# A change to a kernel

A Trainium2 kernel in raw Bass. Each change is traced through the code before it is run; then its result is given, and at the end why.

## The inputs

From the reference program:

~~~python
D_MODEL = 2048
BATCH = 1
SEQ = 256
DEPTH = 1
GRID_W = 64
CTX_LEN = 256
EPS = 1e-6
A_WIDTH = D_MODEL // 2
A_HEAD = 64
A_HEADS = A_WIDTH // A_HEAD
A_DECAY_RANK = 64
A_ICLR_RANK = 64
A_LN_EPS = 64e-5
B_WIDTH = D_MODEL // 2
B_HEADS = 4
B_KEY = B_WIDTH // 2
B_DK = B_KEY // B_HEADS
B_DV = B_WIDTH // B_HEADS
B_GATE_RANK = 16
B_GATE_NORM = 16.0
B_CHUNK = 64
IN_SIZES = (3 * A_WIDTH, A_WIDTH, 2 * A_DECAY_RANK, 2 * A_ICLR_RANK,
            B_KEY, B_KEY, B_WIDTH, B_WIDTH, 2 * B_GATE_RANK, D_MODEL, D_MODEL)
P_IN = 3 * A_WIDTH + A_WIDTH + 2 * A_DECAY_RANK + 2 * A_ICLR_RANK + 2 * B_KEY + 2 * B_WIDTH + 2 * B_GATE_RANK + 2 * D_MODEL
_first_inputs = first_inputs
_narrow_inputs = first_inputs
DEPTH_2 = 2
HEAD_DIM = 128
ROPE_THETA = 10000.0
NORM_EPS = 1e-6
A_HEADS_2 = 8
A_WIDTH_2 = A_HEADS_2 * HEAD_DIM
DIL_CONFIGS = ((128, 1), (512, 4), (2048, 16))
B_VDIM = 2 * HEAD_DIM
B_WIDTH_2 = B_HEADS * B_VDIM
Q_BLOCK = 128
C_HEADS = D_MODEL // HEAD_DIM
def setup_inputs(seed=0):
    out = dict(first_inputs(seed))
    for name, value in second_inputs(seed + 1).items():
        if name != "x":
            out[name + "_2"] = value
    return out
def setup_inputs(seed=0):
    import zlib
    import numpy as np
    out = dict(_drawn_inputs(seed))
    spreads = {}
    factors = {'norm_ab_2': 4.393, 'subln_ab_2': 8.0, 'norm_c_2': 8.0, 'final_norm_2': 2.84}
    for name, (base, spread) in spreads.items():
        noise = np.random.default_rng([zlib.crc32(name.encode()), seed]).standard_normal(out[name].shape)
        drawn = base * np.exp(spread * noise) if base else spread * noise
        out[name] = __import__('jax').numpy.asarray(drawn.astype(out[name].dtype))
    for name, factor in factors.items():
        out[name] = (out[name] * factor).astype(out[name].dtype)
    return out
~~~

## The kernel

This version passes the check below. Parts that the changes do not touch are left out, as marked.

~~~python
import itertools
import math
from contextlib import ExitStack
import concourse.bass as bass
from concourse import mybir
F32 = mybir.dt.float32
F32R = mybir.dt.float32r
ALU = mybir.AluOpType
ACT = mybir.ActivationFunctionType
AX = mybir.AxisListType
P = 128
T = 256
KT = 16
# ... lines 14 to 17 left out
C = 64
# ... lines 19 to 26 left out
U_LORA, U_PAIR, U_GLA, U_MERGE, U_OUT, U_HEAD, U_DIFF = 4, 8, 12, 6, 2, 8, 16
# ... lines 28 to 35 left out
S_CAUS = S_OUT2 + U_OUT * KT
S_OUT3 = S_CAUS + U_HEAD * 16
# ... lines 38 to 52 left out
CN = {}
# ... lines 54 to 61 left out
def build(nc, stream, narrow, xT, par, pair_par, gk_w, consts, consts2, outT):
    ctx = ExitStack()
    with ctx:
        def sb(name, cols, dt=F32, parts=P):
            return ctx.enter_context(nc.sbuf_tensor(name, [parts, cols], dt))
        def sem(name):
            return ctx.enter_context(nc.semaphore(name))
# ... lines 69 to 75 left out
        ident = cns[:, CN["ident"]]
        meanw = cns[:, CN["mean"]]
        headw = cns[:, CN["head"]]
        small = sb("small", 128)
        mod = sb("mod", 96)
        gmul = sb("gmul", 2 * KT)
        ps = ctx.enter_context(nc.psum_tensor("ps", [P, 8, 512], F32))
        free, fresh = [], []
        class Count:
            def __init__(self, handle, base, per, trips):
                self.sem, self.base, self.end = handle, base, base + per * trips
            def wait(self, eng, value):
                eng.wait_ge(self.sem, value + self.base)
# ... lines 89 to 125 left out
        def split_hi(act, slot, s):
# ... lines 127 to 135 left out
            nc.scalar.activation(high, raw[slot], ACT.Copy).then_inc(hi_done, 1)
# ... lines 137 to 159 left out
        def mm_wide(pe, slot, s, bank, hl, k0, first, last, tile_ready=None):
# ... lines 161 to 173 left out
        both = slice(0, 2)
        work_stack = ctx.enter_context(ExitStack())
        NW = UK * NARROW
        with nc.sbuf_tensor("narrows", [P, 4, NW + P - NARROW], F32R) as narrows:
# ... lines 178 to 182 left out
        with nc.sbuf_tensor("before_keys", [P, KEYS_AT], F32), nc.sbuf_tensor("key_sums", [P, 2, 512], F32R) as key_sums:
            key_hi, key_lo = key_sums[:, 0], key_sums[:, 1]
        with nc.sbuf_tensor("before_sums", [P, SUMS_AT], F32), nc.sbuf_tensor("head_sums", [P, 2, T], F32R) as head_sums:
            sum_hi, sum_lo = head_sums[:, 0], head_sums[:, 1]
        early_parts = {}
        for s, at in EARLY_AT.items():
            with nc.sbuf_tensor(f"before_parts{s}", [P, at], F32), nc.sbuf_tensor(f"parts{s}", [P, 2, UK, P], F32R) as parts:
# ... lines 190 to 271 left out
        def act_cond(act):
# ... lines 273 to 275 left out
            nc.scalar.activation(small[:, 32:64], pv[:, PV["cond"]], ACT.Tanh, scale=0.5).then_inc(s_silu, 1)
        def dve_cond(dve):
# ... lines 278 to 286 left out
            nc.vector.tensor_scalar(small[:, 0:32], small[:, 32:64], 0.5, None, ALU.mult).then_inc(s_cond, 1)
# ... lines 288 to 334 left out
        def act_row(act, q):
# ... lines 336 to 338 left out
            nc.scalar.activation(row[:, q % 2, :], ps[:, 1 - q % 2, 0:P], ACT.Copy).then_inc(s_row, 1)
# ... lines 340 to 367 left out
        def act_narrow(act, n):
            act.wait_ge(nraw_in[n], 16)
            nc.scalar.activation(nhi[:, n, 0:NW], nraw[n], ACT.Copy).then_inc(nhi_done, 1)
        def act_mod(act):
# ... lines 372 to 378 left out
            nc.scalar.activation(part, ps[:, 7, :], ACT.Copy).then_inc(s_part, 1)
            act.wait_ge(s_comb, 1)
            act.wait_ge(s_ms, 1)
            nc.scalar.activation(rstd, ps[:, 5, :], ACT.Ln, bias=kst_e, scale=KT * P / 32).then_inc(s_root, 1)
# ... lines 383 to 444 left out
        def act_lora(act):
# ... lines 446 to 452 left out
            nc.scalar.activation(LWA[:, 1, :], ps[:, 3, :], ACT.Copy).then_inc(s_lcp, 1)
# ... lines 454 to 472 left out
        KA = area(1024).rearrange(dd, d=2)
        assert place[0] == KEYS_AT
        BE = area(1024).rearrange(dd, d=2)
        MB = area(1024).rearrange(dd, d=2)
        YY = area(1024).rearrange(dd, d=2)
        XT = area(1024).rearrange(dd, d=2)
# ... lines 479 to 483 left out
        tok1 = area(1024)
        tok2 = area(1024)
        BT = tok1.rearrange("p (d c f) -> p d c f", d=2, c=4)
        KTK = tok2.rearrange("p (d c f) -> p d c f", d=2, c=4)
        VT = area(512).rearrange("p (c f) -> p c f", c=4)
# ... lines 489 to 495 left out
        rc, vc = area(256), area(512)
# ... lines 497 to 504 left out
        kst_ = small[:, 64:68]
# ... lines 506 to 513 left out
        LEVELS = 5
# ... lines 515 to 522 left out
        R = counts("r", names, PAIRS)
# ... lines 524 to 533 left out
        def side(n):
            return slice(C * n, C * n + C)
# ... lines 536 to 594 left out
        def pe_lora_out(pe, j, a):
            apart(pe)
            for d in range(2):
                nc.tensor.matmul(ps[:, 6 + d, :], params[j % 2][side(d), PP_W2 + P * a:PP_W2 + P * a + P],
                                 LWA[side(d), a, :], start=True, stop=True).then_inc(R["lora_mm"].sem, 1)
        def head_sum(out, high, low):
            nc.tensor.matmul(out, headr, high, start=True, stop=False)
            return nc.tensor.matmul(out, headr, low, start=False, stop=True)
        def pe_knorm(pe, j):
# ... lines 604 to 607 left out
            head_sum(ps[:, 0, :], key_hi, key_lo).then_inc(R["nrm_mm"].sem, 1)
# ... lines 609 to 617 left out
        def pe_inverse(pe, i, feed):
            AL, RHO = turns[i % 2], halves[i % 2].rearrange(dd, d=2)
            X = turns[1 - i % 2].rearrange("p d t -> p (d t)")
            def fill(n):
                for _ in range(n):
                    next(feed, None)
# ... lines 624 to 637 left out
            def queries(h):
                for kind, vec in enumerate((BE, KA)):
                    for d in range(2):
                        for c in range(4):
                            o = ((d * 2 + kind) * 2 + c // 2) * C
                            ins = nc.tensor.matmul(ps[side(c % 2), 7, o:o + C], vec[side(h), d, chunk(c)],
                                                   RHO[side(h), d, chunk(c)], start=True, stop=True)
                ins.then_inc(R["prod_q"].sem, 1)
            def merged(lv, d):
                for h, a, e, b in cells():
                    o = (h * 2 + a) * H
                    ins = nc.tensor.matmul(ps[side(e), 2 + 2 * d + b, o:o + H], MB[side(b), d, cell(h, a, e)],
                                           halved(X[side(b), cell_x(d, h, a, e)], lv, d), start=True, stop=True)
                ins.then_inc(R["y_mm"].sem, 1)
            def merged_last():
                for h, a, e, b, d in itertools.product(range(2), repeat=5):
                    o, m, x = (h * 2 + a) * H, cell(h, a, e).start + H * (1 - d), cell_x(d, h, a, e).start + H * d
                    p = quarter(b, d)
                    ins = nc.tensor.matmul(ps[quarter(e, 1 - d), 2 + b, o:o + H], MB[p, d, m:m + H], X[p, x:x + H],
                                           start=True, stop=True)
                ins.then_inc(R["y_mm"].sem, 1)
            def grown(lv, d):
                for h, a, b, e in cells():
                    y = ((b * 2 + h) * 2 + a) * H
                    ins = nc.tensor.matmul(spaced(ps[side(b), 2 + 2 * d + e, :], lv)[:, :, h * 2 + a, :],
                                           XT[side(e), d, cell(h, a, b)],
                                           YY[side(e), d, y:y + H].rearrange("p (q m) -> p q m", m=1 << lv),
                                           start=True, stop=True)
                ins.then_inc(R["x_mm"].sem, 1)
            def grown_last():
                for h, a, b, e, d in itertools.product(range(2), repeat=5):
                    o, y = ((h * 2 + a) * 2 + b) * H, (h * 2 + a) * H
                    x = cell(h, a, b).start + H * (1 - d)
                    p = quarter(e, 1 - d)
# ... lines 672 to 681 stand in the diff
                    ins = nc.tensor.transpose(ps[:, 6, P * t:P * t + P], X[:, P * (t * 2 + d):P * (t * 2 + d) + P], ident)
                ins.then_inc(R["t_mm"].sem, 1)
            def turned(vec):
# ... lines 685 to 702 stand in the diff
                    turned(vc).then_inc(R["vt_mm"].sem, 1)
            def products(lv):
                if lv == 1:
                    R["bt_ok"].wait(pe, i * 2 + 1)
                    keys(0)
                elif lv == 2:
                    R["bt_ok"].wait(pe, i * 2 + 2)
                    keys(1)
                elif lv == 3:
                    R["kt_ok"].wait(pe, i * 2 + 1)
                    R["rho_ok"].wait(pe, i + 1)
                    queries(0)
                elif lv == 4:
                    R["kt_ok"].wait(pe, i * 2 + 2)
# ... lines 717 to 720 left out
            square(BE, AL, 2).then_inc(R["prod_b"].sem, 1)
            fill(1)
            apart(pe)
            square(AL, BE, 4).then_inc(R["prod_a"].sem, 1)
            fill(2)
            R["ka_ok"].wait(pe, i + 1)
            R["zc"].wait(pe, i + 1)
            if i:
                R["ml"].wait(pe, i)
                head_sum(ps[:, 0, 0:T], sum_hi, sum_lo).then_inc(R["mean_mm"].sem, 1)
            fill(2)
            R["ev_mb"].wait(pe, i * 2 + 2)
            apart(pe)
            for lv in range(1, LEVELS):
                for d in range(2):
                    if lv == 1:
                        R["ev_x"].wait(pe, i * 2 + d + 1)
# ... lines 738 to 754 stand in the diff
            fill(1)
# ... lines 756 to 769 stand in the diff
        def pe_scan(pe, i, feed):
            j = i + 1
            AL, RHO = turns[i % 2], halves[i % 2].rearrange(dd, d=2)
            def fill(n):
                for _ in range(n):
                    next(feed, None)
            def taken_in(q):
                for d, h, tile, b, a, e, cols in both_ways(q):
                    ins = nc.tensor.matmul(ps[side(e), 2 + h, 0:C], MK[side(b), d, cell(h, a, e)], VT[side(b), tile, side(h)],
# ... lines 779 to 781 left out
            R["vt_ok"].wait(pe, i + 1)
# ... lines 783 to 787 left out
            for q in range(8):
                old = ST[:, q % 2]
                if q:
# ... lines 791 to 793 left out
                    for d, h, tile, b, a, e, cols in both_ways(q):
                        ins = nc.tensor.matmul(ps[side(e), 2 + h, 0:C], AL[side(h), d, cols], old[side(h), d],
                                               start=False, stop=True, skip_group_check=True)
                    ins.then_inc(R["rhs_mm"].sem, 1)
                fill(fills[q][0])
# ... lines 799 to 880 left out
        def act_pad_k(act, j):
# ... lines 882 to 884 left out
            nc.scalar.activation(padk[:, 1:5, 1:65], image(key_bank(j)), ACT.Copy).then_inc(R["pad_k"].sem, 1)
            nc.scalar.activation(padc[:, 1:257], ps[:, key_bank(j), T:], ACT.Copy).then_inc(R["pad_k"].sem, 1)
        def act_pad_r(act, j):
# ... lines 888 to 890 left out
            nc.scalar.activation(padr[:, 1:5, 1:65], image(0), ACT.Copy).then_inc(R["pad_r"].sem, 1)
        def act_pad_v(act, j):
            act.wait_ge(unit_used, pair_unit(j, 6))
            R["conv_k"].wait(act, j * 12 + 12)
            nc.scalar.activation(padk[:, 1:5, 1:65], image(1), ACT.Copy).then_inc(R["pad_v"].sem, 1)
            nc.scalar.activation(padc[:, 1:257], ps[:, 1, T:], ACT.Copy).then_inc(R["pad_v"].sem, 1)
        def act_exp_neg(act, j):
            R["cw"].wait(act, j * 2 + 2)
            if j:
                R["kt_mm"].wait(act, 2 * j)
            nc.scalar.activation(KA, CW, ACT.Exp, scale=-1.0).then_inc(R["exps"].sem, 1)
# ... lines 902 to 904 left out
        def act_ksq(act, j):
# ... lines 906 to 910 left out
            nc.scalar.activation(key_hi, halves[j % 2], ACT.Copy).then_inc(R["ksh"].sem, 1)
        def act_ysum(act, i):
            R["out_mm"].wait(act, i + 1)
            nc.scalar.activation(ysum, ps[:, 6, 0:T], ACT.Copy).then_inc(R["ys1"].sem, 1)
        def act_square(act, i):
            R["dev_ok"].wait(act, i + 1)
            nc.scalar.activation(ytmp, ydev, ACT.Square, scale=0.125).then_inc(R["dsq"].sem, 1)
        def act_norm_ln(act, j):
            R["nrm_mm"].wait(act, j + 1)
            nc.scalar.activation(halves[j % 2], ps[:, 0, :], ACT.Ln, bias=kst_[:, 0:1]).then_inc(R["lnn"].sem, 1)
        def act_norm_exp(act, j):
            R["lnn"].wait(act, j + 1)
            nc.scalar.activation(halves[j % 2], halves[j % 2], ACT.Exp, scale=-0.5).then_inc(R["rsn"].sem, 1)
        def act_var_ln(act, i, bank=0):
            R["var_mm"].wait(act, i + 1)
            nc.scalar.activation(yrs, ps[:, bank, T:], ACT.Ln, bias=kst_[:, 1:2]).then_inc(R["lnv"].sem, 1)
        def act_var_exp(act, i):
# ... lines 928 to 942 stand in the diff
            R["z_ok"].wait(act, i)
            nc.scalar.activation(zt, ps[:, 0, 0:T], ACT.Copy).then_inc(R["zc"].sem, 1)
            if i:
                R["ys_ok"].wait(act, i)
                nc.scalar.activation(sum_hi, ysum, ACT.Copy).then_inc(R["mh"].sem, 1)
                act_hi(act, i + 1, 3)
                R["dev_ok"].wait(act, i)
                nc.scalar.activation(sum_hi, ydev, ACT.Square, scale=0.125).then_inc(R["vh"].sem, 1)
# ... lines 951 to 954 left out
            turned(1, 0)
            turned(1, 1)
# ... lines 957 to 962 left out
            turned(2, 0)
            turned(2, 1)
            R["bon_ok"].wait(act, i + 1)
            nc.scalar.activation(sum_hi, bon, ACT.Copy).then_inc(R["bh"].sem, 1)
            token_beta(1)
            turned(3, 0)
            turned(3, 1)
# ... lines 970 to 975 left out
                act.dma_start(gkw_all[0:32, :], gk_w.rearrange("r d n -> r (d n)")).then_inc(G["gw_in"].sem, 16)
            token_key(0)
            act_hi(act, i + 1, 4)
            turned(4, 0)
            turned(4, 1)
            token_key(1)
            R["zc"].wait(act, i + 1)
            nc.scalar.activation(zs, zt, ACT.Tanh, scale=0.5).then_inc(R["tz"].sem, 1)
            turned(5, 0)
            R["vt_mm"].wait(act, i + 1)
            nc.scalar.activation(VT, ps[:, 7, :].rearrange("p (c f) -> p c f", c=4), ACT.Copy).then_inc(R["vt_ok"].sem, 1)
            turned(5, 1)
        def act_scan(act, i):
            j = i + 1
            def rhs(q):
                R["rhs_mm"].wait(act, i * 8 + q + 1)
                nc.scalar.activation(RR.rearrange("p (h v) -> p h v", h=2), ps[:, 2:4, 0:C], ACT.Copy)\
                    .then_inc(R["rhs_ev"].sem, 1)
                if 0 < q < 7:
                    kept(q)
            def kept(q):
                R["st_ok"].wait(act, i * 13 + 2 * q - 1)
                for d in range(2):
                    nc.scalar.activation(SD[:, d, :], ST[:, q % 2, d, :], ACT.Copy, scale=decays[i % 2][:, q, d:d + 1])\
                        .then_inc(R["kept"].sem, 1)
            def solved(q):
                R["u_mm"].wait(act, i * 8 + q + 1)
                nc.scalar.activation(UU.rearrange("p (h v) -> p h v", h=2), ps[:, 2:4, C:2 * C], ACT.Copy)\
# ... lines 1004 to 1043 left out
        def act_pairs(act):
# ... lines 1045 to 1048 left out
            nc.scalar.activation(LG[:, :], ps[0:32, 4, :], ACT.Copy).then_inc(s_lcp, 1)
# ... lines 1050 to 1056 left out
            nc.scalar.activation(headr, headw, ACT.Copy).then_inc(R["headr"].sem, 1)
# ... lines 1058 to 1087 left out
        def conv(dve, j, pad, ctx_pad, out, done, ready, weights):
            R[ready[0]].wait(dve, ready[1])
# ... lines 1090 to 1132 left out
        def dve_conv_v(dve, j):
            if j:
                R["vt_mm"].wait(dve, j)
# ... lines 1136 to 1147 left out
        def dve_beta(dve, j):
            R["kkn_ok"].wait(dve, j + 1)
            R["ta_ok"].wait(dve, j * 2 + 2)
            if j:
                R["bt_mm"].wait(dve, 2 * j)
# ... lines 1153 to 1158 left out
        def dve_keyed(dve, j):
            R["exps"].wait(dve, j * 2 + 1)
            R["be1"].wait(dve, j + 1)
            nc.vector.scalar_tensor_tensor(BE, BE, 0.5, KA, ALU.mult, ALU.mult).then_inc(R["be_ok"].sem, 1)
        def dve_keyed_ways(dve, j):
            R["kd"].wait(dve, j + 1)
            nc.vector.tensor_tensor(TA, TA, kc.unsqueeze(1).broadcast_to([P, 2, 512]), ALU.mult).then_inc(R["kd2"].sem, 1)
        def dve_scaled_keys(dve, j):
            R["kd2"].wait(dve, j + 1)
            R["be_ok"].wait(dve, j + 1)
            nc.vector.tensor_tensor(KA, KA, TA, ALU.mult).then_inc(R["ka_ok"].sem, 1)
# ... lines 1170 to 1181 left out
        def dve_rho(dve, j):
            DECS = decays[j % 2]
            R["conv_r"].wait(dve, j * 9 + 9)
            nc.vector.tensor_tensor(halves[j % 2].rearrange("p (d t) -> p d t", d=2), CW[:, :, 0:T],
                                    rc.unsqueeze(1).broadcast_to([P, 2, T]), ALU.mult).then_inc(R["rho_ok"].sem, 1)
# ... lines 1187 to 1199 left out
        def dve_ysum(dve, i):
            R["ys1"].wait(dve, i + 1)
            nc.vector.tensor_tensor(ysum, ps[:, 7, 0:T], ysum, ALU.add).then_inc(R["ys_ok"].sem, 1)
        def dve_ydev(dve, i, bank=0):
            R["mean_mm"].wait(dve, i + 1)
            nc.vector.scalar_tensor_tensor(ydev, ps[:, bank, 0:T], -1.0 / C, ysum, ALU.mult, ALU.add)\
                .then_inc(R["dev_ok"].sem, 1)
        def dve_gated(dve, i):
            pp = params[i % 2]
            R["rsv"].wait(dve, i + 1)
            R["dev_ok"].wait(dve, i + 1)
# ... lines 1211 to 1222 left out
        def dve_inverse(dve, i, conv_v):
            X = turns[1 - i % 2].rearrange("p d t -> p (d t)")
# ... lines 1225 to 1228 left out
            def masked(out, bank, h, mask, signal):
                nc.vector.tensor_tensor(out[:, :, one_head(h)].rearrange("p d (c t) -> p d c t", c=4),
                                        ps[:, bank, :].rearrange("p (d c t) -> p d c t", d=2, c=4),
                                        mask.unsqueeze(2).broadcast_to([P, 2, 4, C]), ALU.mult).then_inc(R[signal].sem, 1)
# ... lines 1233 to 1243 left out
            if i:
                R["mh"].wait(dve, i)
                nc.vector.tensor_tensor(sum_lo, ysum, sum_hi.bitcast(F32), ALU.subtract).then_inc(R["ml"].sem, 1)
            R["prod_a"].wait(dve, i + 1)
            for h in range(2):
                nc.vector.tensor_tensor(X_heads[:, h], ps[:, 4 + h, :].rearrange("p (d a t) -> p d a t", d=2, a=2),
                                        one.unsqueeze(2).broadcast_to([P, 2, 2, P]), ALU.mult).then_inc(R["ev_x1"].sem, 1)
# ... lines 1251 to 1255 left out
            if i:
                dve_ydev(dve, i - 1)
                R["dev_ok"].wait(dve, i)
# ... lines 1259 to 1264 left out
            for lv in range(1, LEVELS):
# ... lines 1266 to 1271 left out
                if lv == 1 and i:
                    R["vh"].wait(dve, i)
                    R["ysq"].wait(dve, i)
                    nc.vector.tensor_tensor(sum_lo, ytmp, sum_hi.bitcast(F32), ALU.subtract).then_inc(R["dsq"].sem, 1)
                if lv == 2 and i:
                    dve_gated(dve, i - 1)
                if lv == 3:
                    R["bh"].wait(dve, i + 1)
                    nc.vector.tensor_tensor(sum_lo, bon, sum_hi.bitcast(F32), ALU.subtract).then_inc(R["bl"].sem, 1)
# ... lines 1281 to 1303 left out
            nc.vector.tensor_tensor(bonp, ps[:, 0, 0:T], vc[:, 0:T], ALU.mult).then_inc(R["bonp_ok"].sem, 1)
# ... lines 1305 to 1349 left out
        def dve_pairs(dve):
            nc.vector.memset(kst_[:, 0:1], 1e-12).then_inc(R["kconst"].sem, 1)
            nc.vector.memset(kst_[:, 1:2], LN_EPS).then_inc(R["kconst"].sem, 1)
            nc.vector.memset(kst_[:, 2:3], 1.0).then_inc(R["kconst"].sem, 1)
# ... lines 1354 to 1422 left out
        def y_high(act, n):
            k = Y_PARTS[n]
            nc.scalar.activation(ahi[:, 1, k, :], y16[:, k, :], ACT.Copy).then_inc(M["yhi"].sem, 1)
# ... lines 1426 to 1435 left out
        def pe_gla_first(pe, feed):
            def fill(n):
                for _ in range(n):
                    next(feed)
# ... lines 1440 to 1442 left out
            R["ys_ok"].wait(pe, PAIRS)
            nc.tensor.matmul(ps[:, 3, 0:T], headw, ysum, start=True, stop=True).then_inc(R["mean_mm"].sem, 1)
            fill(4)
            R["dsq"].wait(pe, PAIRS)
            nc.tensor.matmul(ps[:, 3, T:], headw, ytmp, start=True, stop=True).then_inc(R["var_mm"].sem, 1)
            for _ in feed:
                pass
            R["lnv"].wait(pe, PAIRS)
        def pe_gla(pe, feed):
            for i in range(GH):
# ... lines 1453 to 1485 left out
                ins.then_inc(G["vt_mm"].sem, 1)
# ... lines 1487 to 1494 left out
                G["vt_ok"].wait(pe, i + 1)
# ... lines 1496 to 1542 left out
        def act_gla(act):
            for i in range(GH):
# ... lines 1545 to 1548 left out
                def values(n):
                    act.wait_ge(unit_used, S_GLA + i * U_GLA + (2, 10)[n])
                    if i:
                        G["vt_mm"].wait(act, i)
                    nc.scalar.activation(VF[:, 512 * n:512 * n + 512], ps[:, (1, 3)[n], :], ACT.Copy).then_inc(G["vf_ok"].sem, 1)
# ... lines 1554 to 1568 left out
                nc.scalar.activation(GE, GE, ACT.Ln, bias=kst_[:, 2:3]).then_inc(G["gln"].sem, 1)
# ... lines 1570 to 1598 left out
                G["vt_mm"].wait(act, i + 1)
                nc.scalar.activation(VTG.rearrange("p c f -> p (c f)"), ps[:, 5:7, :].rearrange("p b n -> p (b n)"),
                                     ACT.Copy).then_inc(G["vt_ok"].sem, 1)
                G["kst_mm"].wait(act, i + 1)
                nc.scalar.activation(KST.rearrange("p d c f -> p (d c f)"), ps[:, 2:4, :].rearrange("p b n -> p (b n)"),
                                     ACT.Copy).then_inc(G["kst_ok"].sem, 1)
# ... lines 1605 to 1619 left out
        def dve_gate_weights(dve, i):
# ... lines 1621 to 1628 left out
            nc.vector.tensor_copy(gbias[:, 0:2].unsqueeze(2), gk_b[:, :, i:i + 1]).then_inc(G["gw_ok"].sem, 1)
        def dve_gla(dve):
            nc.vector.memset(kst_[:, 3:4], EPS).then_inc(G["const"].sem, 1)
            nc.vector.tensor_scalar(small[:, 68:70], pv[:, PV["b_norm_g"]], 0.5, None, ALU.mult).then_inc(G["const"].sem, 1)
# ... lines 1633 to 1728 left out
        XR = ctx.enter_context(nc.sbuf_tensor("XR", [P, KT, T], F32))
# ... lines 1730 to 1765 left out
        def act_merge(act):
            with act.Fori(0, KT // 2) as i:
# ... lines 1768 to 1770 left out
                for n in range(2):
# ... lines 1772 to 1781 left out
                    nc.scalar.activation(mhi[:, bass.ds(2 * i + n, 1), :].rearrange("p a t -> p (a t)"), mx[:, n, :],
                                         ACT.Copy).then_inc(M["mhi"].sem, 1)
# ... lines 1784 to 1845 left out
        S = {}
        def out_phase(name, base, gate, hl, ready, gain, width, split, act_then):
# ... lines 1848 to 1851 left out
            def pe_(pe):
                if base == S_OUT1:
                    M["mix"].wait(pe, KT - 1)
                def body(i, first=False):
                    for u in range(2):
                        for n in range(2):
# ... lines 1858 to 1860 left out
                            mm_wide(pe, k % RING, i * RING + k, bank + n, hl, UK * u, u == 0, u == 1,
                                    tile_ready=(lambda t: ready(pe, t)) if first else None)
# ... lines 1863 to 1867 left out
            def act_(act):
                def hi(i, k):
                    split_hi(act, (base + k + LEAD) % RING, (i, RING, base + k + LEAD))
                def tile(i, n):
                    g = i * 2 + n
                    x = XR[:, g, :]
# ... lines 1874 to 1887 left out
                        N["sq"].wait(act, 3 * g + 3)
                        nc.scalar.activation(x, x, ACT.Identity, scale=gain[:, g:g + 1]).then_inc(N["hhi"].sem, 1)
                for k in range(skew, SKEW):
                    hi(0, k)
                last = S_END - LEAD - base
                for i in range(KT // 2):
# ... lines 1894 to 1904 stand in the diff
            def pool_(pool):
                if base == S_OUT3:
                    pool_stream(pool, base, U_OUT * KT - RING)
                    for s in range(S_END - RING + LEAD, S_END):
                        split_lo(pool, s % RING, s)
                else:
                    pool_stream(pool, base, U_OUT * KT)
            def dve_(dve):
                nc.vector.memset(ps[:, 7, 0:width], 0.0).then_inc(N["acc"].sem, 1)
                def pair(i, last=False):
                    for n in range(2):
                        dve.wait_ge(unit_used, i * RING + (base + n + 3))
                        gsl = bass.ds(2 * i + n, 1)
                        x = XR[:, gsl, :].rearrange("p a t -> p (a t)")
# ... lines 1919 to 1967 left out
        VD = ctx.enter_context(nc.sbuf_tensor("VD", [P, 10240], F32))
# ... lines 1969 to 1974 left out
        accs, sr, cs, sn = (VD[:, 8192 + 512 * n:8704 + 512 * n] for n in range(4))
# ... lines 1976 to 1981 left out
        def act_root(act, name, width):
            N = S[name]
            N["a2" if width > T else "a1"].wait(act, 1)
            nc.scalar.activation(sr[:, 0:width], sr[:, 0:width], ACT.Sqrt).then_inc(N["root"].sem, 1)
        def dve_scales(dve, name, width):
            N = S[name]
            N["mm"].wait(dve, 1)
            nc.vector.tensor_scalar(sr[:, 0:T], ps[:, 7, 0:T], EPS, None, ALU.add).then_inc(N["a1"].sem, 1)
# ... lines 1990 to 1994 left out
        def dve_tables(dve, name, part):
            N = S[name]
            held = ps[:, 7, part]
            nc.vector.reciprocal(held, sr[:, part]).then_inc(N["r"].sem, 1)
            N["r"].wait(dve, 1)
            s2 = held.unsqueeze(1).broadcast_to([P, 2, T])
            for new, old in ((sn, sin), (cs, cos)):
                nc.vector.tensor_tensor(new.rearrange("p (b t) -> p b t", b=2), old.rearrange("p (b t) -> p b t", b=2), s2,
                                        ALU.mult).then_inc(N["tab"].sem, 1)
            nc.vector.tensor_copy(sr[:, part], held).then_inc(N["tab"].sem, 1)
            N["tab"].wait(dve, 3)
# ... lines 2006 to 2036 left out
        def act_then_out2(act):
            nc.scalar.activation(small[:, 108:109], kst_[:, 3:4], ACT.Exp)
# ... lines 2039 to 2041 left out
        def pe_final(pe):
            pe_sums(pe, "out3", T)
        def act_then_out3(act):
            N = S["out3"]
            N["mm"].wait(act, 1)
            nc.scalar.activation(sr[:, 0:T], ps[:, 7, 0:T], ACT.Ln, bias=kst_e).then_inc(N["a1"].sem, 1)
            N["a1"].wait(act, 1)
            nc.scalar.activation(ps[:, 7, 0:T], sr[:, 0:T], ACT.Exp, scale=-0.5).then_inc(N["root"].sem, 1)
            nc.scalar.activation(sr[:, T:2 * T], sr[:, 0:T], ACT.Exp, scale=-0.5).then_inc(N["r"].sem, 1)
        def dve_final(dve):
# ... lines 2052 to 2067 stand in the diff
            A = counts(name, ("copy:4 part:4 rot:4 t2:2 t1:2 qk:2 s_mm sm mx nm p rc pn pt_mm pt_ok vf vt_mm vt_ok o_mm zs tz "
                                                 "zz y yhi done xr"), heads)
            mask = cns2[:, CN2[maskname]]
            def pe_(pe):
                def unit(i, k, k0):
                    mm_wide(pe, (base + k) % RING, i * U_HEAD + (base + k), 0, acts[:, :, 0], k0, k0 == 0, k0 > 0)
                def tile(i, k, bank):
                    mm_wide_tile(pe, base, i, U_HEAD, k, bank, acts[:, :, 0])
                def body(i, more):
# ... lines 2077 to 2085 left out
                    for c in range(2):
                        ins = nc.tensor.transpose(ps[:, 5, P * c:P * c + P], vf[:, P * c:P * c + P], ident)
                    ins.then_inc(A["vt_mm"].sem, 1)
                    A["pn"].wait(pe, 2 * i + 2)
                    for c in range(3):
                        ins = nc.tensor.transpose(ps[:, 4, P * c:P * c + P], sm[:, P * c:P * c + P], ident)
# ... lines 2092 to 2094 left out
                    A["vt_ok"].wait(pe, i + 1)
# ... lines 2096 to 2101 left out
                S[out]["done"].wait(pe, KT - 1)
                for u in range(2):
                    mm_wide(pe, (base + u) % RING, base + u, 0, acts[:, :, 0], UK * u, u == 0, u == 1,
                            tile_ready=lambda k: ready[0].wait(pe, k + 1))
# ... lines 2106 to 2109 left out
            def act_(act):
                with act.Fori(0, heads) as i:
# ... lines 2112 to 2135 left out
                    A["vt_mm"].wait(act, i + 1)
                    nc.scalar.activation(vt.rearrange("p c f -> p (c f)"), ps[:, 5, 0:T], ACT.Copy).then_inc(A["vt_ok"].sem, 1)
                    A["pt_mm"].wait(act, i + 1)
                    nc.scalar.activation(pt, ps[:, 4, 0:3 * P], ACT.Copy).then_inc(A["pt_ok"].sem, 1)
# ... lines 2140 to 2146 left out
            def dve_(dve):
                def body(i, first=False):
# ... lines 2149 to 2160 left out
                    if first and residual:
                        nc.vector.reciprocal(sr[:, 0:T], sr[:, 0:T]).then_inc(L["r1"].sem, 1)
# ... lines 2163 to 2170 left out
                    for k in range(2):
                        nc.vector.tensor_reduce(smx[:, k:k + 1], rows(sm, k), AX.X, ALU.max).then_inc(A["mx"].sem, 1)
# ... lines 2173 to 2218 left out
        def diff_phase(name, base, heads, y0, scale):
# ... lines 2220 to 2226 left out
            def pe_(pe):
                def unit(i, k, k0):
                    mm_wide(pe, (base + k) % RING, i * U_DIFF + (base + k), 0, acts[:, :, 0], k0, k0 == 0, k0 > 0)
                def body(i, more):
# ... lines 2231 to 2253 left out
                    ins.then_inc(B["vt_mm"].sem, 1)
# ... lines 2255 to 2260 left out
                    B["vt_ok"].wait(pe, i + 1)
# ... lines 2262 to 2281 left out
            def act_(act):
                with act.Fori(0, heads) as i:
# ... lines 2284 to 2286 left out
                    def turned(n):
                        act.wait_ge(unit_used, i * U_DIFF + (base + 2 * n + 2))
                        B["qk"].wait(act, 4 * i)
                        parts_copy(act, rot2[:, n // 2, n % 2 * T:n % 2 * T + T], n).then_inc(B["copy"].sem, 1)
                        B["part"].wait(act, 8 * i + n + 1)
                        for h in range(2):
                            nc.scalar.activation(ps[64 * h:64 * h + 64, n, T:], ps[64 - 64 * h:128 - 64 * h, n, 0:T], ACT.Copy)\
                                .then_inc(B["rot"].sem, 1)
# ... lines 2295 to 2318 left out
                    B["vt_mm"].wait(act, i + 1)
                    nc.scalar.activation(vt2.rearrange("p c f -> p (c f)"), ps[:, 7, :], ACT.Copy)\
                        .then_inc(B["vt_ok"].sem, 1)
# ... lines 2322 to 2324 left out
                    nc.scalar.activation(pt, ps[:, 6, 0:3 * P], ACT.Copy).then_inc(B["pt_ok"].sem, 1)
# ... lines 2326 to 2342 left out
            def dve_(dve):
                with dve.Fori(0, heads) as i:
# ... lines 2345 to 2396 left out
                    nc.vector.tensor_tensor(halves2(yv2), halves2(ps[:, 4, :]),
                                            rs2.unsqueeze(1).broadcast_to([P, 2, T]), ALU.mult).then_inc(B["y1"].sem, 1)
# ... lines 2399 to 2416 left out
        pe_dil, act_dil, dve_dil, dil = head_phase("dil", S_DIL, 8, "dil", 0, "out1", h2, sr[:, T:], pe_after_out1, True)
        pe_diff, act_diff, dve_diff, diff = diff_phase("diff", S_DIFF, 4, 8, sr[:, T:])
        pe_out2, act_out2, pool_out2, dve_out2, h3 = out_phase(
            "out2", S_OUT2, False, acts[:, :, 1],
            lambda pe, k: dil[0].wait(pe, k + 1) if k < 8 else diff[0].wait(pe, (k - 8) // 2 + 1),
            pv[:, PV["norm_c"]], T, True, act_then_out2)
        pe_caus, act_caus, dve_caus, caus = head_phase("caus", S_CAUS, 16, "caus", 0, "out2", h3, sr[:, 0:T], pe_after_out2, False)
        pe_out3, act_out3, pool_out3, dve_out3, _ = out_phase("out3", S_OUT3, False, acts[:, :, 1],
                                                              lambda pe, k: caus[0].wait(pe, k + 1), pv[:, PV["final_norm"]], T,
# ... lines 2426 to 2436 stand in the diff
            sp_start(sp)
            open_counts(sp)
            sp_mod(sp)
            sp_pairs(sp)
            sp_loop(sp, S_GLA, S_MERGE - S_GLA)
            sp_merge(sp)
# ... lines 2443 to 2445 left out
        def _(pool):
# ... lines 2447 to 2453 left out
            pool_stream(pool, S_CAUS, S_OUT3 - S_CAUS)
# ... lines 2455 to 2516 left out
    earlier = np.where(back == 0, s < t, s > t)
# ... lines 2518 to 2546 left out
def kernel(x, c, ctx, c_ctx, w_mod, b_mod, norm_g, w_in, conv_w, a_w0, a_w2, a_a0, a_a2, a_k_k, a_k_a,
# ... lines 2548 to 2554 left out
        K, N = w.shape
# ... lines 2556 to 2610 left out
    outT = nc.dram_tensor("outT", (P, KT, T), F32, kind="ExternalOutput").ap()
# ... lines 2612 to 2614 left out
~~~

## The check

Each version is built for the chip and then run in the instruction-level simulator with its race detector on. The run must end, and the outputs must be finite and agree with the reference within bounds. A version can fail by a data race, a semaphore race, a deadlock, NaN or inf, wrong values, a read of memory that it has not written, or a refusal by the build. The simulator fills memory that was never written with NaN and refuses most reads of bytes that still belong to an earlier tile. The race detector takes semaphore waits and drains, with what follows from them, as order. Queue order serves between TensorE's matmuls and transposes, except in the row-tile case below; on another engine it does not order a compute instruction's write after an earlier compute instruction's read, whatever the distance. It also counts as data races, when nothing orders them, two engines on one PSUM bank and 32-partition quadrant, reads included; two matmuls from different row tiles of one tiling mode into one bank and quadrant; and two Pool instructions in which different Q7 cores both read or both write the same 16 partitions, the cores being counted from each operand's start partition. A wait on an engine's compute instruction covers its earlier compute instructions. Most reads of SBUF or PSUM bytes last written under another tensor's name are refused, padding included.

## Change 1, to the kernel above

~~~diff
--- before.py
+++ after.py
@@ -672,10 +672,17 @@
                     ins = nc.tensor.matmul(ps[quarter(e, d), 4, o:o + H], YY5[p, b, y:y + H], XT[p, d, x:x + H],
                                            start=True, stop=True)
                 ins.then_inc(R["xtf_mm"].sem, 1)
+            def turn_tiles(lv):
+                R["xt_ev"].wait(pe, i * 10 + 2 * lv - 2)
+                if lv == 2 and i:
+                    R["lnv"].wait(pe, i)
+                for d, t, b in itertools.product(range(2), range(4), range(2)):
+                    o, x = C * (4 * d + t), P * (t * 2 + d)
+                    ins = nc.tensor.transpose(ps[:, (6, 0)[b], o:o + C], X[side(b), x:x + P], ident[side(b), side(b)])
+                ins.then_inc(R["t_mm"].sem, 2)
             def turn(lv, d):
-                n = (lv - 1) * 2 + d
-                if n:
-                    R["xt_ev"].wait(pe, i * 10 + n)
+                if d:
+                    R["xt_ev"].wait(pe, i * 10 + 1)
                 elif i:
                     R["ys_ok"].wait(pe, i)
                 for t in range(4):
@@ -685,18 +692,23 @@
                 for t in range(4):
                     ins = nc.tensor.transpose(ps[:, 7, P * t:P * t + P], vec[:, P * t:P * t + P], ident)
                 return ins
+            def turned_tiles(vec):
+                for t, h in itertools.product(range(4), range(2)):
+                    ins = nc.tensor.transpose(ps[:, 6 + h, C * t:C * t + C], vec[side(h), P * t:P * t + P],
+                                              ident[side(h), side(h)])
+                return ins
             def to_tokens(lv):
                 if lv == 1:
                     turned(BE[:, 0, :]).then_inc(R["bt_mm"].sem, 1)
                 elif lv == 2:
                     R["ev_mk"].wait(pe, i * 2 + 1)
-                    turned(BE[:, 1, :]).then_inc(R["bt_mm"].sem, 1)
+                    turned_tiles(BE[:, 1, :]).then_inc(R["bt_mm"].sem, 1)
                 elif lv == 3:
                     R["ev_mk"].wait(pe, i * 2 + 2)
-                    turned(KA[:, 0, :]).then_inc(R["kt_mm"].sem, 1)
+                    turned_tiles(KA[:, 0, :]).then_inc(R["kt_mm"].sem, 1)
                 elif lv == 4:
                     R["ev_q"].wait(pe, i * 2 + 1)
-                    turned(KA[:, 1, :]).then_inc(R["kt_mm"].sem, 1)
+                    turned_tiles(KA[:, 1, :]).then_inc(R["kt_mm"].sem, 1)
                 else:
                     R["ev_q"].wait(pe, i * 2 + 2)
                     R["conv_v"].wait(pe, i * 12 + 12)
@@ -738,17 +750,23 @@
                     else:
                         R["x_up"].wait(pe, i * 8 + (lv - 2) * 2 + d + 1)
                     merged(lv, d)
-                turn(lv, 0)
+                if lv == 1:
+                    turn(lv, 0)
+                else:
+                    turn_tiles(lv)
                 fill(1)
-                to_tokens(lv)
-                turn(lv, 1)
-                if lv == 1 and i:
-                    R["dsq"].wait(pe, i)
-                    head_sum(ps[:, 0, T:], sum_hi, sum_lo).then_inc(R["var_mm"].sem, 1)
+                if lv == 1:
+                    to_tokens(lv)
+                    turn(lv, 1)
+                    if i:
+                        R["dsq"].wait(pe, i)
+                        head_sum(ps[:, 0, T:], sum_hi, sum_lo).then_inc(R["var_mm"].sem, 1)
                 fill(1)
                 apart(pe)
+                R["xt_ev"].wait(pe, i * 10 + lv * 2)
+                if lv > 1:
+                    to_tokens(lv)
                 for d in range(2):
-                    R["xt_ev"].wait(pe, i * 10 + (lv - 1) * 2 + d + 1)
                     R["y_ev"].wait(pe, i * 9 + (lv - 1) * 2 + d + 1)
                     grown(lv, d)
                 products(lv)
@@ -756,14 +774,12 @@
             R["x_up"].wait(pe, i * 8 + 8)
             apart(pe)
             merged_last()
-            turn(LEVELS, 0)
+            turn_tiles(LEVELS)
             to_tokens(LEVELS)
-            fill(1)
-            turn(LEVELS, 1)
+            fill(2)
+            R["xt_ev"].wait(pe, i * 10 + 10)
             R["bl"].wait(pe, i + 1)
             head_sum(ps[:, 0, 0:T], sum_hi, sum_lo).then_inc(R["bonus_mm"].sem, 1)
-            fill(1)
-            R["xt_ev"].wait(pe, i * 10 + 10)
             R["y_ev"].wait(pe, i * 9 + 9)
             apart(pe)
             grown_last()
@@ -928,15 +944,26 @@
             R["lnv"].wait(act, i + 1)
             nc.scalar.activation(yrs, yrs, ACT.Exp, scale=-0.5).then_inc(R["rsv"].sem, 1)
         def act_inverse(act, i):
-            def turned(lv, d):
-                R["t_mm"].wait(act, i * 10 + (lv - 1) * 2 + d + 1)
-                nc.scalar.activation(XT[:, d, :], ps[:, 6, :], ACT.Copy).then_inc(R["xt_ev"].sem, 1)
+            def turned(lv, n):
+                R["t_mm"].wait(act, i * 10 + (lv - 1) * 2 + n + 1)
+                if lv == 1:
+                    nc.scalar.activation(XT[:, n, :], ps[:, 6, :], ACT.Copy).then_inc(R["xt_ev"].sem, 1)
+                else:
+                    out = XT.rearrange("p d (c b t) -> p (d c) b t", b=2, t=C)[:, :, n, :]
+                    nc.scalar.activation(out, ps[:, (6, 0)[n], :].rearrange("p (c t) -> p c t", t=C), ACT.Copy)\
+                        .then_inc(R["xt_ev"].sem, 1)
+            def by_token(out):
+                return nc.scalar.activation(out.rearrange("p (t h c) -> p t h c", h=2, c=C),
+                                            ps[:, 6:8, 0:T].rearrange("p h (t c) -> p t h c", c=C), ACT.Copy)
             def token_beta(d):
                 R["bt_mm"].wait(act, i * 2 + d + 1)
-                nc.scalar.activation(tok1[:, 512 * d:512 * d + 512], ps[:, 7, :], ACT.Copy).then_inc(R["bt_ok"].sem, 1)
+                if d:
+                    by_token(tok1[:, 512:1024]).then_inc(R["bt_ok"].sem, 1)
+                else:
+                    nc.scalar.activation(tok1[:, 0:512], ps[:, 7, :], ACT.Copy).then_inc(R["bt_ok"].sem, 1)
             def token_key(d):
                 R["kt_mm"].wait(act, i * 2 + d + 1)
-                nc.scalar.activation(tok2[:, 512 * d:512 * d + 512], ps[:, 7, :], ACT.Copy).then_inc(R["kt_ok"].sem, 1)
+                by_token(tok2[:, 512 * d:512 * d + 512]).then_inc(R["kt_ok"].sem, 1)
             if i:
                 act_ysum(act, i - 1)
             act.wait_ge(unit_used, pair_unit(i, 8))
@@ -1894,11 +1921,10 @@
                     for k, n in ((3, 0), (4, 1), (5, None), (6, None)):
                         if base != S_OUT3 or i * RING + k < last:
                             hi(i, k)
-                        if i == KT // 2 - 1 and k == (4 if base == S_OUT3 else 5):
-                            nc.scalar.activation(small[:, 106:107], kst_[:, 3:4], ACT.Ln if base == S_OUT3 else ACT.Sqrt)
                         if n is not None:
                             tile(i, n)
                         if i == KT // 2 - 1 and k == 5:
+                            nc.scalar.activation(small[:, 106:107], kst_[:, 3:4], ACT.Ln if base == S_OUT3 else ACT.Sqrt)
                             if base != S_OUT3:
                                 act_root(act, name, width)
                             act_then(act)
@@ -2052,16 +2078,15 @@
             N = S["out3"]
             N["root"].wait(dve, 1)
             N["hhi"].wait(dve, KT)
-            for k, n in ((4, 2), (6, 2), (8, 4), (12, 4)):
-                nc.vector.tensor_tensor(XR[:, k:k + n, :], XR[:, k:k + n, :],
-                                        ps[:, 7, 0:T].unsqueeze(1).broadcast_to([P, n, T]), ALU.mult).then_inc(N["x"].sem, 1)
+            for k in range(4, KT, 4):
+                nc.vector.tensor_tensor(XR[:, k:k + 4, :], XR[:, k:k + 4, :],
+                                        ps[:, 7, 0:T].unsqueeze(1).broadcast_to([P, 4, T]), ALU.mult).then_inc(N["x"].sem, 1)
         def pool_final(pool):
             N = S["out3"]
             N["r"].wait(pool, 1)
             N["hhi"].wait(pool, KT)
-            for k in (0, 2):
-                nc.gpsimd.tensor_tensor(XR[:, k:k + 2, :], XR[:, k:k + 2, :], sr[:, T:2 * T].unsqueeze(1).broadcast_to([P, 2, T]),
-                                        ALU.mult).then_inc(N["tab"].sem, 1)
+            nc.gpsimd.tensor_tensor(XR[:, 0:4, :], XR[:, 0:4, :], sr[:, T:2 * T].unsqueeze(1).broadcast_to([P, 4, T]),
+                                    ALU.mult).then_inc(N["tab"].sem, 1)
         def rows(v, k):
             return v[:, 0:P] if k == 0 else v[:, P:3 * P]
         def head_phase(name, base, heads, maskname, y0, out, ready, scale, pe_between, residual):
@@ -2426,11 +2451,13 @@
                                                               False, act_then_out3)
         stored = sem("stored")
         def sp_store(sp):
-            for k, n, ready, value in ((4, 2, "x", 1), (6, 2, "x", 2), (0, 2, "tab", 1), (8, 4, "x", 3), (2, 2, "tab", 2),
-                                       (12, 4, "x", 4)):
-                S["out3"][ready].wait(sp, value)
-                sp.dma_start(outT[:, k:k + n, :], XR[:, k:k + n, :]).then_inc(stored, 16)
-            sp.wait_ge(stored, 96)
+            for k in (4, 8, 0, 12):
+                if k:
+                    S["out3"]["x"].wait(sp, k // 4)
+                else:
+                    S["out3"]["tab"].wait(sp, 1)
+                sp.dma_start(outT[:, k:k + 4, :], XR[:, k:k + 4, :]).then_inc(stored, 16)
+            sp.wait_ge(stored, 64)
         block = ctx.enter_context(nc.Block())
         @block.sync
         def _(sp):
~~~

### Trace

1. The diff in order.
 - `turn_tiles(lv)`: 16 half-height transposes of X into banks 6 and 0, `t_mm` +2. `turn` is kept for level 1.
 - `turned_tiles`: BE and KA into columns 0:256 of banks 6 and 7.
 - Level loop and level 5: `to_tokens`, the `xt_ev` wait, the fills and the bonus sum move.
 - `act_inverse`: strided copies into XT, tok1, tok2.
 - `out_phase`: the dummy Ln/Sqrt on `small[:, 106:107]` moves.
 - `dve_final`, `pool_final`, `sp_store`: groups of four, signals `x` 1..3, `tab` 1, `stored` 64.

2. Layout of `turn_tiles`. For d=1, t=2, b=1, `o = 64*(4+2) = 384` and `x = 128*5 = 640`; bank 0 columns 384:448 receive the transpose of `X[64:128, 640:768]`. The old result was `XT[:, 1, 256:384]`, with rows 64..127 of X at columns 320:384. The new view `p d (c b t) -> p (d c) b t` sends group 4*1+2=6, b=1 to d=1, column 2*128+64=320. They agree. First and last trips: o=0 and o=448, ending at 512, one bank. Strides 512 and 128 merge, since 4*128=512.

3. Operands of the transposes. Input is 64 partitions by 128, identity `ident[side(b), side(b)]` is the diagonal 64x64 block on the same partitions, output is 128 by 64 fp32. For b=1 both inputs start at partition 64, a permitted row tile, and the output starts at partition 0. The Trainium skill's tensor engine page fixes the row position by the operands' start partition, which fits.

4. Do different row tiles meet in one bank? `turn_tiles` puts row tile 0 only in bank 6 and row tile 1 only in bank 0. `turned_tiles` puts h=0 in bank 6 and h=1 in bank 7. Bank 7 also takes `queries(h)`: `queries(0)` comes from row tile 0 at level 3, and `to_tokens(4)` then writes bank 7 from row tile 1. It first waits `ev_q` i*2+1, which follows that product's reading. `to_tokens(2)` and (3) wait `ev_mk` 1 and 2 likewise. In the other direction, `products(2)`, (3), (4) wait `bt_ok` 2, `kt_ok` 1, `kt_ok` 2. Each change of row tile has a semaphore round trip.

5. Bank 6 now serves two purposes. At level 2 the order is `turn_tiles(2)`, fills, wait `xt_ev` i*10+4, `to_tokens(2)`. Both XT copies are finished before bank 6 is overwritten. The next writer is `turn_tiles(3)`, which waits only `xt_ev` i*10+4; could ACT still be reading bank 6 in `by_token`? `products(2)` stands before it and waits `bt_ok` i*2+2, signalled by that read. Levels 3 and 4 close by `kt_ok` 1 and 2. At level 5 `turned(vc)` stays in bank 7.

6. Bank 0. For i=0 the z copy is the reader of 0:T, and PE waits `zc` i+1 before the loop. For i=3, mean is read by `dve_ydev` and variance by `act_var_ln`. `turn_tiles(2)` waits `lnv` 3, and `lnv` follows `var_mm`, which follows `dsq`. The printed `dsq` producer waits `vh`, itself after `dev_ok`, so the mean read is covered too. At level 5 the bonus sum writes `ps[:, 0, 0:T]` only after `xt_ev` i*10+10, so both bank reads are done. The feed's bank is in left-out lines; the passing code held mean and variance in bank 0 between the same fills. Fills sum to 5+8+1+2=16 both ways, so no additional feed step enters the inverse.

7. Does the `lnv` wait form a cycle? ACT must issue the Ln before `turned(2, 0)`. Its position is left out; there is room at lines 957 to 962, so it likely stands there. `var_mm` is issued in level 1, ahead of the wait. No cycle shows.

8. Semaphore counts. Level 1 adds 1+1 to `t_mm`, levels 2..5 add 2 each: 10 per pair. ACT waits i*10+3 and +4 at level 2, both met by the one increment to i*10+4; the last is i*10+10. `xt_ev` still rises ten times. PE waits i*10+1 inside `turn(1, 1)`, i*10+2 at level 1's end, i*10+8 in `turn_tiles(5)`. An increment of 2 is no ambiguity; the skill's overview names 1 for compute, so a small legality doubt remains.

9. ACT order against PE at level 3. PE: turn, two fills, `xt_ev` 6, `to_tokens(3)`. ACT: `turned(3, 0)`, `turned(3, 1)`, `token_key(0)`, then `act_hi(act, i + 1, 4)`. The second fill now precedes the tokens; does it need hi part 4? It is step 11 of 16; with UK=8 tiles to a unit, by `UK * u` over KT=16, that is unit 1, not 4. At level 2, `token_beta(1)` follows both XT copies, matching PE. At level 5, ACT waits `vt_mm` between copies; PE issues it before any wait on `xt_ev` 10.

10. Could ACT overwrite XT under `grown(lv - 1)`? Both copies wait `t_mm` of level lv, issued after it on PE, and such a wait covers earlier instructions. X is rewritten only after `grown` signals, which follows `turn_tiles`. BE and KA writers wait `bt_mm` and `kt_mm` 2j, which moved with the reads.

11. `by_token`. For t=3, h=1, source bank 7 columns 192:256 goes to 3*128+64=448..511, the old position of channels 64..127. Both operands carry partition plus three dimensions of 4, 2, 64. `products` waits keep PE away from both banks meanwhile.

12. Dummy activation: same output column on the same engine, placed just before `act_root` or `act_then`; no signal attached.

13. Final stage. DVE writes XR 4:8, 8:12, 12:16 with `x` 1, 2, 3; Pool writes 0:4 with `tab` 1. SP waits x 1, x 2, tab 1, x 3 and sends four DMAs, 4*16=64, as waited. Pool reads `sr`, DVE reads bank 7, and XR ranges are disjoint. Any declared totals close with no later phase.

14. The riskiest new access is bank 6 under `turn_tiles(lv + 1)` after `by_token`; the `bt_ok` and `kt_ok` waits in `products` close it, and bank 0 is closed by `lnv` and `xt_ev` i*10+10. The remaining doubt is the feed's hidden waits and the increment of 2. The forecast is a pass.

Verdict before the run: it passes the check (chance of passing: 82 in 100).

### Result

The version passed the check. It also gave the right result on a Trainium2 chip.

## Why change 1 passed

A near version failed with a data race:

~~~text
PsumBankConflict: PSUM bank conflict (core 0): DVE READ(ps) and the earlier Activation READ(ps) both use PSUM bank 2, partitions 0-31, and nothing orders them: the earlier instruction is Activation instruction #92 and engine DVE is only synchronized with Activation instructions through #89.
Prior Instruction I-1315 : ACT Activation wait:S[r_t_mm]>=2 out=[dt.float32@W_set+9216:[[20000, 128], [1, 512]]] in=[dt.float32@ps_set+1280:[[4096, 128], [64, 4], [512, 2], [1, 64]], 0, 1, 0] func=ActivationFunctionType.Copy  update:S[r_xt_ev]++1
[cut]
~~~

From that version to this one (the hunks that bear on the fault; 4 others are left out):

~~~diff
--- before.py
+++ after.py
@@ -673,35 +673,45 @@
                                            start=True, stop=True)
                 ins.then_inc(R["xtf_mm"].sem, 1)
-            def turn(d):
-                for t, b in itertools.product(range(4), range(2)):
-                    o, x = T + C * t, P * (t * 2 + d)
-                    ins = nc.tensor.transpose(ps[:, 2 + 2 * d + b, o:o + C], X[side(b), x:x + P], ident[side(b), side(b)])
+            def turn_tiles(lv):
+                R["xt_ev"].wait(pe, i * 10 + 2 * lv - 2)
+                if lv == 2 and i:
+                    R["lnv"].wait(pe, i)
+                for d, t, b in itertools.product(range(2), range(4), range(2)):
+                    o, x = C * (4 * d + t), P * (t * 2 + d)
+                    ins = nc.tensor.transpose(ps[:, (6, 0)[b], o:o + C], X[side(b), x:x + P], ident[side(b), side(b)])
+                ins.then_inc(R["t_mm"].sem, 2)
+            def turn(lv, d):
+                if d:
+                    R["xt_ev"].wait(pe, i * 10 + 1)
+                elif i:
+                    R["ys_ok"].wait(pe, i)
+                for t in range(4):
+                    ins = nc.tensor.transpose(ps[:, 6, P * t:P * t + P], X[:, P * (t * 2 + d):P * (t * 2 + d) + P], ident)
                 ins.then_inc(R["t_mm"].sem, 1)
-            def turned(vec, o):
+            def turned(vec):
+                for t in range(4):
+                    ins = nc.tensor.transpose(ps[:, 7, P * t:P * t + P], vec[:, P * t:P * t + P], ident)
+                return ins
+            def turned_tiles(vec):
                 for t, h in itertools.product(range(4), range(2)):
-                    ins = nc.tensor.transpose(ps[:, 7 * h, o + C * t:o + C * t + C], vec[side(h), P * t:P * t + P],
+                    ins = nc.tensor.transpose(ps[:, 6 + h, C * t:C * t + C], vec[side(h), P * t:P * t + P],
                                               ident[side(h), side(h)])
                 return ins
             def to_tokens(lv):
                 if lv == 1:
-                    if i:
-                        R["ys_ok"].wait(pe, i)
-                        R["dev_ok"].wait(pe, i)
-                    turned(BE[:, 0, :], 0).then_inc(R["bt_mm"].sem, 1)
+                    turned(BE[:, 0, :]).then_inc(R["bt_mm"].sem, 1)
                 elif lv == 2:
                     R["ev_mk"].wait(pe, i * 2 + 1)
-                    turned(BE[:, 1, :], 0).then_inc(R["bt_mm"].sem, 1)
+                    turned_tiles(BE[:, 1, :]).then_inc(R["bt_mm"].sem, 1)
                 elif lv == 3:
                     R["ev_mk"].wait(pe, i * 2 + 2)
-                    turned(KA[:, 0, :], 0).then_inc(R["kt_mm"].sem, 1)
+                    turned_tiles(KA[:, 0, :]).then_inc(R["kt_mm"].sem, 1)
                 elif lv == 4:
                     R["ev_q"].wait(pe, i * 2 + 1)
-                    turned(KA[:, 1, :], 0).then_inc(R["kt_mm"].sem, 1)
+                    turned_tiles(KA[:, 1, :]).then_inc(R["kt_mm"].sem, 1)
                 else:
-                    if i:
-                        R["lnv"].wait(pe, i)
                     R["ev_q"].wait(pe, i * 2 + 2)
                     R["conv_v"].wait(pe, i * 12 + 12)
-                    turned(vc, T).then_inc(R["vt_mm"].sem, 1)
+                    turned(vc).then_inc(R["vt_mm"].sem, 1)
             def products(lv):
                 if lv == 1:
@@ -741,14 +751,21 @@
                         R["x_up"].wait(pe, i * 8 + (lv - 2) * 2 + d + 1)
                     merged(lv, d)
-                    turn(d)
-                to_tokens(lv)
+                if lv == 1:
+                    turn(lv, 0)
+                else:
+                    turn_tiles(lv)
                 fill(1)
-                if lv == 1 and i:
-                    R["dsq"].wait(pe, i)
-                    head_sum(ps[:, 0, T:], sum_hi, sum_lo).then_inc(R["var_mm"].sem, 1)
+                if lv == 1:
+                    to_tokens(lv)
+                    turn(lv, 1)
+                    if i:
+                        R["dsq"].wait(pe, i)
+                        head_sum(ps[:, 0, T:], sum_hi, sum_lo).then_inc(R["var_mm"].sem, 1)
                 fill(1)
                 apart(pe)
+                R["xt_ev"].wait(pe, i * 10 + lv * 2)
+                if lv > 1:
+                    to_tokens(lv)
                 for d in range(2):
-                    R["xt_ev"].wait(pe, i * 10 + (lv - 1) * 2 + d + 1)
                     R["y_ev"].wait(pe, i * 9 + (lv - 1) * 2 + d + 1)
                     grown(lv, d)
@@ -758,12 +775,10 @@
             apart(pe)
             merged_last()
-            turn(0)
-            turn(1)
+            turn_tiles(LEVELS)
             to_tokens(LEVELS)
-            fill(1)
+            fill(2)
+            R["xt_ev"].wait(pe, i * 10 + 10)
             R["bl"].wait(pe, i + 1)
             head_sum(ps[:, 0, 0:T], sum_hi, sum_lo).then_inc(R["bonus_mm"].sem, 1)
-            fill(1)
-            R["xt_ev"].wait(pe, i * 10 + 10)
             R["y_ev"].wait(pe, i * 9 + 9)
             apart(pe)
@@ -930,18 +945,24 @@
             nc.scalar.activation(yrs, yrs, ACT.Exp, scale=-0.5).then_inc(R["rsv"].sem, 1)
         def act_inverse(act, i):
-            def turned(lv, d):
-                R["t_mm"].wait(act, i * 10 + (lv - 1) * 2 + d + 1)
-                nc.scalar.activation(XT[:, d, :].rearrange("p (c b t) -> p c b t", b=2, t=C),
-                                     ps[:, 2 + 2 * d:4 + 2 * d, T:].rearrange("p b (c t) -> p c b t", t=C), ACT.Copy)\
-                    .then_inc(R["xt_ev"].sem, 1)
-            def by_token(out, o):
+            def turned(lv, n):
+                R["t_mm"].wait(act, i * 10 + (lv - 1) * 2 + n + 1)
+                if lv == 1:
+                    nc.scalar.activation(XT[:, n, :], ps[:, 6, :], ACT.Copy).then_inc(R["xt_ev"].sem, 1)
+                else:
+                    out = XT.rearrange("p d (c b t) -> p (d c) b t", b=2, t=C)[:, :, n, :]
+                    nc.scalar.activation(out, ps[:, (6, 0)[n], :].rearrange("p (c t) -> p c t", t=C), ACT.Copy)\
+                        .then_inc(R["xt_ev"].sem, 1)
+            def by_token(out):
                 return nc.scalar.activation(out.rearrange("p (t h c) -> p t h c", h=2, c=C),
-                                            ps[:, 0:8:7, o:o + T].rearrange("p h (t c) -> p t h c", c=C), ACT.Copy)
+                                            ps[:, 6:8, 0:T].rearrange("p h (t c) -> p t h c", c=C), ACT.Copy)
             def token_beta(d):
                 R["bt_mm"].wait(act, i * 2 + d + 1)
-                by_token(tok1[:, 512 * d:512 * d + 512], 0).then_inc(R["bt_ok"].sem, 1)
+                if d:
+                    by_token(tok1[:, 512:1024]).then_inc(R["bt_ok"].sem, 1)
+                else:
+                    nc.scalar.activation(tok1[:, 0:512], ps[:, 7, :], ACT.Copy).then_inc(R["bt_ok"].sem, 1)
             def token_key(d):
                 R["kt_mm"].wait(act, i * 2 + d + 1)
-                by_token(tok2[:, 512 * d:512 * d + 512], 0).then_inc(R["kt_ok"].sem, 1)
+                by_token(tok2[:, 512 * d:512 * d + 512]).then_inc(R["kt_ok"].sem, 1)
             if i:
                 act_ysum(act, i - 1)
~~~

The place most easily broken is where the transposed tiles land, because ACT reads them while DVE reads other results.

`merged` writes `2 + 2 * d + b`, so banks 2 to 5, and their reader signals `y_ev` (its lines are left out). In the near version `turn` wrote `ps[:, 2 + 2 * d + b, o:o + C]`, the upper halves of those banks. The message's ACT input starts at 1280 = 2*512 + 256, bank 2 column 256, and has a dimension of step 512 and count 2, so it covers banks 2 and 3. The DVE reader is not named. Likely it is the evacuation of `merged`. Disjoint columns do not help: the check's rule, and the PSUM skill page, count two engines' reads of one bank and quadrant.

This version writes `ps[:, (6, 0)[b], o:o + C]`, outside banks 2 to 5. In bank 0 the earlier DVE mean read is ahead of `dsq`, `var_mm` and `lnv`, and `turn_tiles(2)` waits `R["lnv"].wait(pe, i)`. The later bonus read follows `bonus_mm`, issued after `R["xt_ev"].wait(pe, i * 10 + 10)`. Bank 6 is refilled with tokens only after `xt_ev` `lv * 2`. The waits on `bt_ok` and `kt_ok` in `products` free it again.

The trace in hindsight. The forecast was right. Steps 5 and 6 decided it, with the bank 0 and bank 6 waits. The recounts hold: `t_mm` rises by 10 per pair (two increments of 1 and four of 2), 16 fills, 4*16 = 64. The trace did not name the gain the near run shows, that ACT's XT reads stay out of banks 2 to 5. Step 7 placed the Ln by inference in left-out lines, and step 9 guessed one feed step per tile. Step 4's level 2 and 3 part leans on the unprinted `keys`, and step 6 left the feed's bank open. The pass settles in the simulator, and the right result on the chip agrees, that the increment of 2 is accepted, that no deadlock arises and that the feed is compatible.

To carry over. When transposes are moved to other PSUM banks, list every engine that reads each bank in the same interval, reads against reads and disjoint columns included. Then find the semaphore chain between each pair.
